# A change to a kernel

A Trainium2 kernel in raw Bass. Each change is traced through the code before it is run; then its result is given, and at the end why.

## The inputs

From the reference program:

~~~python
D_MODEL = 1024
BATCH = 1
SEQ = 2048
DEPTH = 1
GRID_W = 64
CTX_LEN = 256
MIX_W = D_MODEL
HEAD_DIM = 64
GDN_W = MIX_W // 2
HGRN_W = MIX_W - GDN_W
GDN_HEADS = GDN_W // HEAD_DIM
HGRN_HEADS = HGRN_W // HEAD_DIM
CONV_W = 3
CHUNK = 64
D_FF = 4 * D_MODEL
N_MOD = 6
EPS = 1e-6
LB_FLOOR = 1e-30
IN_SIZES = (3 * GDN_W, GDN_W, 4 * GDN_HEADS, HGRN_W, HGRN_W, HGRN_W, HGRN_W, HGRN_W)
N_IN = 4 * GDN_W + 4 * GDN_HEADS + 5 * HGRN_W
kernel_name = 'hybrid_gdn_hgrn2_prefix_dit'
_drawn_inputs = setup_inputs
def setup_inputs(seed: int = 0) -> dict:
    key = jax.random.key(seed)
    ks = jax.random.split(key, 20)
    nrm = lambda k, shape, s: jax.random.normal(k, shape, jnp.float32) * s
    x = nrm(ks[0], (BATCH, SEQ, D_MODEL), 1.0)
    c = nrm(ks[1], (BATCH, D_MODEL), 1.0)
    ctx = nrm(ks[2], (BATCH, CTX_LEN, D_MODEL), 1.0)
    c_ctx = nrm(ks[3], (D_MODEL,), 1.0)
    w_mod = nrm(ks[4], (DEPTH, D_MODEL, N_MOD * D_MODEL), D_MODEL ** -0.5)
    b_mod = nrm(ks[5], (DEPTH, N_MOD * D_MODEL), 0.02)
    norm1_g = 1.0 + nrm(ks[6], (DEPTH, D_MODEL), 0.05)
    norm2_g = 1.0 + nrm(ks[7], (DEPTH, D_MODEL), 0.05)
    w_in = nrm(ks[8], (DEPTH, D_MODEL, N_IN), D_MODEL ** -0.5)
    conv_w = nrm(ks[9], (DEPTH, CONV_W, 3 * GDN_W), CONV_W ** -0.5)
    a_log = jnp.log(jax.random.uniform(ks[10], (DEPTH, 2, GDN_HEADS), jnp.float32, 1.0, 16.0))
    dt_bias = jnp.log(jnp.expm1(jax.random.uniform(ks[11], (DEPTH, 2, GDN_HEADS), jnp.float32, 1e-3, 1e-1)))
    gdn_norm_g = 1.0 + nrm(ks[12], (DEPTH, HEAD_DIM), 0.05)
    hgrn_norm_g = 1.0 + nrm(ks[13], (DEPTH, HEAD_DIM), 0.05)
    lb_logits = nrm(ks[14], (DEPTH, 2, HGRN_W), 0.5)
    w_out = nrm(ks[15], (DEPTH, MIX_W, D_MODEL), MIX_W ** -0.5)
    w_mlp1 = nrm(ks[16], (DEPTH, D_MODEL, D_FF), D_MODEL ** -0.5)
    w_mlp2 = nrm(ks[17], (DEPTH, D_FF, D_MODEL), D_FF ** -0.5)
    final_g = 1.0 + nrm(ks[18], (D_MODEL,), 0.05)
    return {'x': x, 'c': c, 'ctx': ctx, 'c_ctx': c_ctx, 'w_mod': w_mod, 'b_mod': b_mod,
            'norm1_g': norm1_g, 'norm2_g': norm2_g, 'w_in': w_in, 'conv_w': conv_w,
            'a_log': a_log, 'dt_bias': dt_bias, 'gdn_norm_g': gdn_norm_g, 'hgrn_norm_g': hgrn_norm_g,
            'lb_logits': lb_logits, 'w_out': w_out, 'w_mlp1': w_mlp1, 'w_mlp2': w_mlp2, 'final_g': final_g}
def setup_inputs(seed=0):
    import zlib
    import numpy as np
    out = dict(_drawn_inputs(seed))
    spreads = {}
    factors = {'ctx': 6.992, 'c_ctx': 5.646, 'gdn_norm_g': 3.738, 'hgrn_norm_g': 4.815}
    for name, (base, spread) in spreads.items():
        noise = np.random.default_rng([zlib.crc32(name.encode()), seed]).standard_normal(out[name].shape)
        drawn = base * np.exp(spread * noise) if base else spread * noise
        out[name] = __import__('jax').numpy.asarray(drawn.astype(out[name].dtype))
    for name, factor in factors.items():
        out[name] = (out[name] * factor).astype(out[name].dtype)
    return out
~~~

## The kernel

This version passes the check below. Parts that the changes do not touch are left out, as marked.

~~~python
from contextlib import ExitStack
import numpy as np
import concourse.bass as bass
from concourse import mybir
from concourse.alu_op_type import AluOpType as ALU
F32 = mybir.dt.float32
F32R = mybir.dt.float32r
I32 = mybir.dt.int32
ACT = mybir.ActivationFunctionType
AX_X = mybir.AxisListType.X
ds = bass.ds
P = 128
# ... lines 13 to 15 left out
TOK = CTX + SEQ
HD = 64
HEADS = 8
PAIRS = HEADS // 2
GRID_W = 64
ROWS = SEQ // GRID_W
CH = 64
NCH = TOK // CH
# ... lines 24 to 29 left out
TB = 512
# ... lines 31 to 35 left out
K_INCL, K_EYE, K_L1T, K_LV, K_SEL, K_LAST = 3, 4, 5, 6, 16, 18
# ... lines 37 to 71 left out
def prime(eng, *sems):
    for s in sems:
        eng.sem_inc(s, 1)
M_SHIFT1, M_GATE1, M_SHIFT2, M_GATE2, M_XSHIFT = 0, 16, 24, 40, 48
def phase_front(nc, e):
# ... lines 77 to 80 left out
    with nc.cleanup_on_exit(), ExitStack() as ctx:
        def sb(n, s, dt=F32):
            return ctx.enter_context(nc.sbuf_tensor(n, s, dt))
        def sem(n):
            return nc.alloc_semaphore(name="n_" + n)
# ... lines 86 to 365 left out
def phase_project(nc, e):
    with ExitStack() as ctx:
        def sb(n, s, dt=F32):
            return ctx.enter_context(nc.sbuf_tensor(n, s, dt))
        def sem(n):
            return ctx.enter_context(nc.semaphore(n))
# ... lines 372 to 443 left out
        with nc.Block() as block:
            @block.sync
            def _(sp):
# ... lines 447 to 467 left out
                def store(m):
# ... lines 469 to 471 left out
                    for h in range(2):
                        d = e.skqv[t % 2 * HD:(t % 2 + 1) * HD, :, t // 2 * 2 + (1, 0, 2)[k] * PAIRS + h, :]
                        r = y[h * HD:(h + 1) * HD, :].rearrange("p (c t) -> p c t", t=CH)
                        sp.dma_start(d[:, 0:NCH, :], r).then_inc(y_out[m % 2], 16)
                        sp.dma_start(d[:, NCH:NCH + CCH, :], r[:, 0:CCH]).then_inc(y_out[m % 2], 16)
# ... lines 477 to 556 left out
            def _(pool):
# ... lines 558 to 563 left out
                for x in range(MC * KT):
# ... lines 565 to 579 left out
                    if k == KT - 1:
                        pool.sem_inc(m_acc, 1)
# ... lines 582 to 584 left out
            def _(act):
# ... lines 586 to 591 left out
                nc.scalar.activation(whi[:, 0].rearrange("p k (q r) -> p k q r", q=4),
                                     raw[:, 0, :, 0:AB_W].unsqueeze(2).to_broadcast([P, KT, 4, AB_W]), ACT.Copy).then_inc(w_hi, 1)
# ... lines 594 to 604 left out
                act.sem_inc(ab_a, 5)
# ... lines 606 to 639 left out
                for m in range(QKV):
# ... lines 641 to 661 left out
                    if m >= QK:
                        act.wait_ge(act_y, 5 * m + 5)
                        act.sem_inc(y_ready[m % 2], 1)
                def one_kind(kind, col, has, b):
                    bl = blocks_of(has)
                    n = len(bl)
                    with act.Fori(0, TILES // 2) as i:
                        for u in range(2):
# ... lines 670 to 698 left out
                            act.sem_inc(act_y, n)
                            if kind in ("ga", "hv", "gb"):
                                act.sem_inc(y_ready[u], 1)
                walk(one_kind)
            @block.vector
            def _(dve):
# ... lines 705 to 724 left out
                dve.memset(m[:, 0:AL:CH], 0.0).then_inc(ab_d, 1)
# ... lines 726 to 728 left out
                dve.memset(m[:, 0:AL:CH], 1.0).then_inc(ab_d, 1)
                dve.memset(m[:, CH - 1:AL:CH], 0.0).then_inc(ab_d, 1)
# ... lines 731 to 753 left out
                for m in range(QKV):
                    split(m % 2, m + 3)
                    conv(m, 0)
                    if 1 <= m <= QK:
# ... lines 758 to 760 left out
                        dve.sem_inc(y_ready[(m - 1) % 2], 1)
# ... lines 762 to 771 left out
                def one_kind(kind, col, has, b):
                    with dve.Fori(0, TILES // 2) as i:
                        for u in range(2):
# ... lines 775 to 777 left out
                            if kind in ("hff", "hfb"):
# ... lines 779 to 786 left out
                                dve.sem_inc(y_ready[u], 1)
                            if kind == "hq":
# ... lines 789 to 791 left out
                                dve.sem_inc(y_ready[u], 1)
# ... lines 793 to 799 left out
Q_GAM, Q_CN, Q_BETA, Q_KDEC, Q_EG, Q_EGO, Q_REST = range(7)
def at(i, n0, per, c):
    return n0 * per + c if i is None else i * per + (n0 * per + c)
# ... lines 803 to 812 left out
        last = dve.tensor_tensor_scan(sc[HD:P, h, a + 1:b], f[HD:P, h, a:b - 1], one[1], 1.0, ALU.mult, ALU.mult)
# ... lines 814 to 835 left out
def phase_gdn(nc, e):
    with nc.cleanup_on_exit(), ExitStack() as ctx:
        def sb(n, s, dt=F32):
            return ctx.enter_context(nc.sbuf_tensor(n, s, dt))
        def sem(n):
            return nc.alloc_semaphore(name=n)
        W = [2, PAIRS, CH]
        msk = sb("g_msk", [P, K_PAIR + 1 - K_INCL, P])
        rows = sb("g_rows", [72, 8, P])
        colq = sb("g_colq", [P, 7, NCH, 2, PAIRS])
        glq = sb("g_glq", [P, NCH, 2 * PAIRS])
# ... lines 847 to 853 stand in the diff
        kd, z, vn, o1, o, s, s1 = (sb("g_" + n, [P, *W]) for n in ("kd", "z", "vn", "o1", "o", "s", "s1"))
        carry = sb("g_carry", [1, 8])
        pa, pc, pb, pd = (ctx.enter_context(nc.psum_tensor("g_p" + n, [P, 2, *W], F32)) for n in "acbd")
        const_in, rows_in, turned, prep, prep_a = (sem("g_" + n) for n in ("const", "rows_in", "turned", "prep", "prep_a"))
        kqa_in, kvb_in, qb_in, grow_in, o_out, go = (sem("g_" + n) for n in ("kqa_in", "kvb_in", "qb_in", "grow_in", "oout", "go"))
        kkq_done, kv_turned, ks_done, qs_done = sem("g_kkq"), sem("g_kv"), sem("g_ks"), sem("g_qs")
        k_turned = sem("g_kt")
        tz_done, kdvn_done, amvn_done = sem("g_tz"), sem("g_kdvn"), sem("g_amvn")
        tx_done, pa_done, pred_done = sem("g_tx"), sem("g_pa"), sem("g_pred")
        tx_clear = sem("g_txc")
        tx2_done, pa2_done, pred2_done = sem("g_tx2"), sem("g_pa2"), sem("g_pred2")
        tx_ready, tx2_ready, tx_rest = sem("g_txr"), sem("g_txr2"), sem("g_txrest")
        nn_ready, tt_half, tt_init, am_ready, kd_ready = sem("g_nn"), sem("g_tth"), sem("g_tti"), sem("g_am"), sem("g_kd")
# ... lines 867 to 873 stand in the diff
        def wide(k):
            return slot(k).rearrange("p (g t) -> p g t", g=2).unsqueeze(2).to_broadcast([P, *W])
        def heads_first(t):
            return t.rearrange("p g (w y) t -> p y (g w) t", y=2)
# ... lines 878 to 883 left out
        def replace(eng, t, src, l):
            n = edge(l)
            for g in range(2):
                to = t[:, :, 2 * g:2 * g + 2, :].rearrange("p y w t -> p y (w t)")
                new = banks(src)[:, :, (2 * P + n) * g:(2 * P + n) * g + P]
                where = msk[:, K_LV + 2 * l + g - K_INCL:K_LV + 2 * l + g - K_INCL + 1, :].to_broadcast([P, 2, P]).bitcast(I32)
# ... lines 890 to 892 left out
        def col(t):
            return t.unsqueeze(3).to_broadcast([P, *W])
# ... lines 895 to 898 left out
        def steps(eng, first, body):
            first()
            body(None, 0, True, False, True)
            with eng.Fori(0, NCH - 2) as i:
                body(i, 1, True, True, True)
            body(None, NCH - 1, True, True, False)
            body(None, NCH, False, True, False)
        def steps_by_two(eng, first, body):
            first()
            body(None, 0, True, False, True)
            with eng.Fori(0, (NCH - 2) // 2) as i:
                body(i, 1, True, True, True)
                body(i, 2, True, True, True)
            body(None, NCH - 1, True, True, False)
            body(None, NCH, False, True, False)
        def by_two(i, n0, per, c):
            return n0 * per + c if i is None else i * (2 * per) + (n0 * per + c)
        def chunks(i, n):
            if i is None:
                return n, NCH + CCH - 1 - n
            return i + n, i * (-1) + (NCH + CCH - 1 - n)
        with nc.Block() as block:
            @block.sync
            def _(sp):
                prime(sp, o_out)
                def load_rows(i, n):
                    for g in range(2):
                        v = e.sgam[g][ds(chunks(i, n)[g], 1)].rearrange("c (a h) t -> h c a t", h=2)
                        for h in range(2):
                            sp.dma_start(grow[h * HD:(h + 1) * HD, g:g + 1],
                                         v[h].unsqueeze(0).to_broadcast([HD, 1, PAIRS, CH])).then_inc(grow_in, 16)
                def load_kqa(i, n):
                    for g in range(2):
                        src = e.skqv[:, ds(chunks(i, n)[g], 1), 0:2 * PAIRS]
                        sp.dma_start(kqa[:, g].rearrange("p (c j) a t -> p c (j a t)", c=1),
# ... lines 934 to 947 left out
                def first():
# ... lines 949 to 958 left out
                    sp.wait_ge(d_ready, 1)
                    load_rows(None, 1)
                def body(i, n):
                    if i is not None or n < NCH - 2:
                        sp.wait_ge(d_ready, at(i, n, 1, 2))
                        load_rows(i, n + 2)
                    if i is not None or n < NCH:
                        sp.wait_ge(kkq_done, at(i, n, 1, 1))
                        load_kqa(i, n + 1)
                    if i is not None or n > 1:
                        store(i, n - 2)
                    if i is not None or n < NCH:
                        if i is not None or n:
                            sp.wait_ge(ks_done, at(i, n, 1, 0))
                        load_kvb(i, n)
                        if i is not None or n:
                            sp.wait_ge(qs_done, at(i, n, 1, 0))
                        load_qb(i, n)
# ... lines 977 to 988 left out
                sp.wait_ge(o_out, 32 * NCH + 1)
            @block.tensor
            def _(pe):
                def to_tokens(out, l, r, straight=True):
                    for g in range(2):
                        for w in range(2):
                            for b in range(2):
                                for h in range(2):
                                    y = w if straight else w ^ h
                                    last = nc.tensor.matmul(out(halves(h), b, 2 * g + y), l(halves(b), g, 2 * w + h),
                                                            r(halves(b), g, 2 * w + h), start=True, stop=True)
                    return last
# ... lines 1001 to 1046 left out
                def part(t, first, second):
                    def view(r, y, a):
                        at = (first, second)[a // 2] + a % 2 * CH
                        return banks(t)[r, y, at:at + CH]
# ... lines 1051 to 1055 left out
                def side(t, w):
                    return lambda r, g, a: t[r, g, w, a, :]
                def chan(t, j):
                    return lambda r, g, a: t[r, g, j, a, :]
# ... lines 1060 to 1067 left out
                def first():
                    warm(4)
                    pe.wait_ge(rows_in, 16 * 8)
                    for j in range(8):
                        last = nc.tensor.transpose(
                            (pa, pc)[j // 4][:, 0].rearrange("p w a t -> p (w a t)")[:, 72 * (j % 4):72 * (j % 4) + 72],
# ... lines 1074 to 1078 left out
                    tot = pa[:, 1].rearrange("p w a t -> p (w a t)")
                    for d in range(2):
                        nc.tensor.matmul(tot[:, 144 * d:144 * d + 144], slot(K_SEL + d), colq[:, Q_GAM, :, d, :], start=True, stop=True)
                    nc.tensor.matmul(pc[:, 1].rearrange("p w a t -> p (w a t)")[:, 0:288], slot(K_PAIR),
                                     colq[:, Q_BETA], start=True, stop=True)
                    for d in range(2):
                        for h in range(2):
                            n = 2 * d + h
                            for b in range(2):
                                last = nc.tensor.matmul(
                                    pb[halves(b), 0].rearrange("p w a t -> p (w a t)")[:, 72 * n:72 * n + 72],
                                    slot(K_LAST + d)[:, halves(h)], colq[:, Q_GAM, :, d, b::2], start=True, stop=True)
                    last.then_inc(turned, 1)
                    warm(2)
                    pe.wait_ge(prep, 5)
                    pe.wait_ge(prep_a, 1)
                    gram(None, 0)
                    warm(3)
# ... lines 1097 to 1113 stand in the diff
                        turn(turned_at(pa, l), inverse(tt))
                        to_channels(straight(pa, l), tile(nn), inverse(tt)).then_inc(tx_done, 1)
                    def grown(l):
                        pe.wait_ge(tx_ready, at(i, n, 3, l + 1))
                        pe.wait_ge(tx_rest, at(i, n, 3, l + 1))
                        pe.sem_inc(go, 1)
                        to_tokens(straight(pa, l), by_head(turned_at(txs, l)), by_head(straight(txs, l))).then_inc(pa_done, 1)
                    def late_product(l):
                        pe.wait_ge(pred2_done, at(i, m, 3, l - 2))
                        pe.wait_ge(nn2_ready, at(i, m, 1, 1))
                        pe.sem_inc(go, 1)
                        turn(turned_at(pc, l), inverse(tt2))
                        to_channels(straight(pc, l), tile(nn2), inverse(tt2)).then_inc(tx2_done, 1)
                    def late_grown(l):
                        pe.wait_ge(tx2_ready, at(i, m, 2, l - 2))
                        pe.sem_inc(go, 1)
                        to_tokens(straight(pc, l), by_head(turned_at(txs2, l)), by_head(straight(txs2, l))).then_inc(pa2_done, 1)
                    def handed_grown():
                        pe.wait_ge(tx_ready, at(i, n, 3, 3))
# ... lines 1133 to 1138 stand in the diff
                        pe.wait_ge(kvb_in, at(i, n, 32, 32))
                        if c:
                            pe.wait_ge(o1_ready, at(i, m, 1, 1))
                        pe.sem_inc(go, 1)
                        turn(side(pd, 0), chan(kvb, 0), 1).then_inc(k_turned, 1)
                    def turn_values():
                        if c:
                            pe.wait_ge(vn_ready, at(i, m, 1, 1))
                        pe.sem_inc(go, 1)
                        turn(side(pb, 1), chan(kvb, 1)).then_inc(kv_turned, 1)
                    def ks():
                        pe.wait_ge(s_ready, at(i, m, 1, 1))
                        pe.wait_ge(o_ready, at(i, m, 1, 1))
                        pe.sem_inc(go, 1)
                        to_tokens(side(pb, 0), chan(kvb, 0), of_state).then_inc(ks_done, 1)
                    def qs():
                        pe.wait_ge(z_ready, at(i, m, 1, 1))
                        pe.wait_ge(qb_in, at(i, m, 32, 32))
                        pe.sem_inc(go, 1)
                        to_tokens(side(pd, 0), tile(qb), of_state, False).then_inc(qs_done, 1)
                    def tz():
                        pe.wait_ge(pred2_done, at(i, m, 3, 3))
# ... lines 1161 to 1166 stand in the diff
                    def amvn():
                        pe.wait_ge(amb_ready, at(i, m, 1, 1))
                        pe.wait_ge(vn_ready, at(i, m, 1, 1))
                        pe.sem_inc(go, 1)
                        back(side(pb, 0), tile(amb), tile(vn)).then_inc(amvn_done, 1)
# ... lines 1172 to 1195 left out
                    if c:
                        qs()
                        late_grown(4)
                    if a:
# ... lines 1200 to 1219 stand in the diff
                at = by_two
                def distances(i, n):
                    act.wait_ge(d_ready, at(i, n, 1, 1))
                    nc.scalar.activation(dd[:, :, :, :], dd[:, :, :, :], ACT.Abs).then_inc(abs_ready, 1)
                def decays(i, n):
                    act.wait_ge(abs_ready, at(i, n, 1, 1))
                    if i is not None or n:
                        act.wait_ge(nn_ready, at(i, n, 1, 0))
                    nc.scalar.activation(ee[:, :, :, :], dd[:, :, :, :], ACT.Exp, scale=-1.0).then_inc(exp_ready, 1)
                def first():
                    act.dma_start(msk[:, :, :], e.consts[:, K_INCL:K_PAIR + 1, :]).then_inc(const_in, 16)
                    for g in range(2):
                        act.dma_start(kqa[:, g].rearrange("p (c j) a t -> p c (j a t)", c=1),
# ... lines 1233 to 1254 left out
                def body(i, n, a, c, pre):
                    m = n - 1
                    def take(l):
                        act.wait_ge(tx_done, at(i, n, 3, l + 1))
                        nc.scalar.activation(needed(txs[:, 0:1], l), needed(pa[:, 0:1], l), ACT.Copy).then_inc(tx_ready, 1)
                    def late_take(l):
                        act.wait_ge(tx2_done, at(i, m, 2, l - 2))
                        nc.scalar.activation(needed(txs2[:, :], l), needed(pc[:, :], l), ACT.Copy).then_inc(tx2_ready, 1)
                    def keep_am():
                        act.wait_ge(am_ready, at(i, n, 1, 1))
                        if c:
                            act.wait_ge(amvn_done, at(i, n, 1, 0))
                        src = am[n % 2]
                        nc.scalar.activation(amb[:, :, 0:2, :], src[:, :, 0:2, :], ACT.Copy)
                        nc.scalar.activation(amb[halves(1), :, 2:4, :], src[halves(0), :, 2:4, :], ACT.Copy)
                        nc.scalar.activation(amb[halves(0), :, 2:4, :], src[halves(1), :, 2:4, :], ACT.Copy).then_inc(amb_ready, 1)
                    def hand_nn():
                        act.wait_ge(nn_ready, at(i, n, 1, 1))
                        if c:
                            act.wait_ge(tx2_done, at(i, m, 2, 2))
                        nc.scalar.activation(nn2[:, :, :, :], nn[:, :, :, :], ACT.Copy).then_inc(nn2_ready, 1)
                    def hand_tt():
                        act.wait_ge(pred_done, at(i, n, 2, 2))
                        if c:
                            act.wait_ge(tz_done, at(i, m, 1, 1))
                        nc.scalar.activation(tt2[:, :, :, :], tt[:, :, :, :], ACT.Copy).then_inc(tt2_ready, 1)
                    if a:
                        take(0)
                    if c:
                        late_take(3)
                    if pre:
                        distances(i, n + 1)
                        decays(i, n + 1)
                    if a:
                        take(1)
                    if c:
                        late_take(4)
                    if a:
                        hand_nn()
                        take(2)
                    if a:
                        hand_tt()
                        keep_am()
                steps_by_two(act, first, body)
# ... lines 1299 to 1304 stand in the diff
                    pool.wait_ge(grow_in, at(i, n, 64, 64))
# ... lines 1306 to 1318 stand in the diff
                def take_colb(i, n):
                    st = i + n if i is not None else n
                    nc.gpsimd.tensor_copy(colb[:, :, :, :].unsqueeze(2), colq[:, Q_KDEC:Q_REST, ds(st, 1)])
                    nc.gpsimd.tensor_copy(glb[:, :, :].rearrange("p g (o s) -> p o (g s)", o=1),
                                          glq[:, ds(st, 1)]).then_inc(colb_ready, 1)
                def first():
                    nc.gpsimd.memset(s[:, :, :, :], 0.0).then_inc(s_ready, 1)
                    nc.gpsimd.memset(txs[:, :, :, :, :], 0.0)
                    nc.gpsimd.memset(txs2[:, :, :, :, :], 0.0).then_inc(tx_clear, 1)
                    pool.wait_ge(prep, 5)
                    pool.wait_ge(const_in, 16)
# ... lines 1330 to 1346 stand in the diff
                        pool.wait_ge(colb_ready, at(i, m, 1, 1))
# ... lines 1348 to 1353 stand in the diff
                            pool.wait_ge(s1_ready, at(i, m, 1, 1))
                        take_colb(i, n)
                steps(pool, first, body)
            @block.vector
# ... lines 1358 to 1378 stand in the diff
                    for y, k in ((pa, Q_GAM), (pc, Q_BETA)):
                        v = y[:, 0].rearrange("p w a t -> p (w a t)")
                        for d in range(2):
# ... lines 1382 to 1387 left out
                    tot = pa[:, 1].rearrange("p w a t -> p (w a t)")
                    for d in range(2):
                        near = tot[:, 144 * d:144 * d + 144].rearrange("p (c a) -> p c a", a=PAIRS)
# ... lines 1391 to 1398 stand in the diff
                    context_scans(dve, e, 0, 5)
                def body(i, n, a, c, pre):
                    m = n - 1
                    def take_rest(i, n, l):
                        dve.wait_ge(tx_done, at(i, n, 3, l + 1))
                        dve.tensor_copy(needed(txs[:, 1:2], l), needed(pa[:, 1:2], l)).then_inc(tx_rest, 1)
                    def grow_block(l):
                        dve.wait_ge(pa_done, at(i, n, 2, l + 1))
                        dve.memset(carry[:, l:l + 1], 0.0)
                        replace(dve, tt, pa, l).then_inc(pred_done, 1)
                    def late_block(l):
                        dve.wait_ge(pa2_done, at(i, m, 3, l - 1))
                        dve.memset(carry[:, l:l + 1], 0.0)
                        replace(dve, tt2, pc, l).then_inc(pred2_done, 1)
                    def solved():
                        dve.wait_ge(tz_done, at(i, m, 1, 1))
                        dve.tensor_copy(vn[:, :, :, :], pb[:, :, 1]).then_inc(vn_ready, 1)
                    def handed_block():
                        dve.wait_ge(pa2_done, at(i, n, 3, 1))
                        dve.wait_ge(tt2_ready, at(i, n, 1, 1))
                        dve.memset(carry[:, 2:3], 0.0)
                        replace(dve, tt2, pc, 2).then_inc(pred2_done, 1)
                    def keys():
# ... lines 1422 to 1425 left out
                        dve.tensor_tensor(heads_first(kd), pd[:, :, 0], heads_first(col(colb[:, Q_KDEC - 3])), ALU.mult).then_inc(kd_ready, 1)
                    def residual():
                        dve.wait_ge(colb_ready, at(i, m, 1, 1))
                        dve.wait_ge(ks_done, at(i, m, 1, 1))
                        dve.tensor_tensor(heads_first(z), pb[:, :, 0], heads_first(col(colb[:, Q_EG - 3])), ALU.mult).then_inc(z_half, 1)
                    def residual_end():
                        dve.wait_ge(z_half, at(i, m, 1, 1))
                        dve.wait_ge(kv_turned, at(i, m, 1, 1))
                        dve.tensor_tensor(heads_first(z), heads_first(z), pb[:, :, 1], ALU.subtract).then_inc(z_ready, 1)
                    def carried():
                        dve.wait_ge(qs_done, at(i, m, 1, 1))
                        dve.tensor_tensor(heads_first(o1), pd[:, :, 0], heads_first(col(colb[:, Q_EGO - 3])), ALU.mult).then_inc(o1_ready, 1)
                    def state():
                        dve.wait_ge(kdvn_done, at(i, m, 1, 1))
                        dve.wait_ge(s1_ready, at(i, m, 1, 1))
                        dve.tensor_tensor(s[:, :, :, :], s1[:, :, :, :], pd[:, :, 1], ALU.add).then_inc(s_ready, 1)
# ... lines 1442 to 1450 left out
                    if i is None and n == NCH:
# ... lines 1452 to 1456 left out
                    if c:
                        late_block(3)
# ... lines 1459 to 1463 left out
                    if i is None and n == NCH:
                        context_scans(dve, e, 14, 16)
                    if a:
                        grow_block(1)
# ... lines 1468 to 1475 stand in the diff
                        solved()
# ... lines 1477 to 1488 stand in the diff
                    if a:
                        keys()
                steps_by_two(dve, first, body)
def phase_hgrn_context(nc, e):
    with ExitStack() as ctx:
        def sb(n, s, dt=F32):
            return ctx.enter_context(nc.sbuf_tensor(n, s, dt))
        def sem(n):
            return ctx.enter_context(nc.semaphore(n))
# ... lines 1498 to 1502 left out
        with nc.Block() as block:
            @block.vector
            def _(dve):
                dve.wait_ge(turned, 2)
                dve.tensor_copy(kt[:, 8:16, :].rearrange("p (b a) t -> p b (a t)", b=2), ps[:, 2:4, :]).then_inc(copied, 1)
                for j in range(4):
                    dve.wait_ge(summed, j + 1)
                    for lo, slot in ((0, j // 2), (HD, 1 - j // 2)):
                        last = dve.tensor_copy(e.delta[lo:lo + HD, slot, HB * (j % 2):HB * (j % 2) + HB, :].rearrange("p h d -> p (h d)"),
# ... lines 1512 to 1542 left out
def phase_hgrn_chunks(nc, e):
    with nc.cleanup_on_exit(), ExitStack() as ctx:
        def sb(n, s, dt=F32):
            return ctx.enter_context(nc.sbuf_tensor(n, s, dt))
        def sem(n):
            return nc.alloc_semaphore(name=n)
# ... lines 1549 to 1554 left out
        W = [HEADS, C2]
# ... lines 1556 to 1560 left out
        am, ax = (turns(n, [P, HEADS, HD]) for n in ("am", "ax"))
# ... lines 1562 to 1564 left out
        pf, pb = (ctx.enter_context(nc.psum_tensor(f"b_p{n}", [P, 2, HEADS, HD], F32)) for n in "fb")
        px = ctx.enter_context(nc.psum_tensor("b_px", [P, 2, HEADS, HD], F32))
        py = ctx.enter_context(nc.psum_tensor("b_py", [P, PAIRS, C2], F32))
        const_in, go, load_go, warm = sem("b_const"), sem("b_go"), sem("b_load_go"), sem("b_warm")
        f_in, k_in, q_in, v_in = ([[e.b_in[n][g], sem(f"b_{n}_in{g}1")] for g in range(2)] for n in "fkqv")
        v_turned, vt_ready, seed, a_seed = sems("v_turned"), sems("vt"), sems("seed"), sems("a_seed")
# ... lines 1571 to 1577 left out
        def at(i, j, per, c):
            return j * per + c if i is None else i * (2 * per) + (j * per + c)
# ... lines 1580 to 1615 left out
        with nc.Block() as block:
            @block.sync
            def _(sp):
# ... lines 1619 to 1631 left out
                def q_free(g, i, m):
                    if again(i, m):
                        sp.wait_ge(seed[g], at(i, m, 1, -1))
                        sp.sem_inc(load_go, 1)
                        sp.wait_ge(q_up[g], at(i, m, L2, 1 - 2 * L2))
                        sp.sem_inc(load_go, 1)
                def f_free(g, i, m):
                    if again(i, m):
                        sp.wait_ge(q_up[g], at(i, m, L2, 1 - 2 * L2))
                        sp.sem_inc(load_go, 1)
                        sp.wait_ge(k_up[g], at(i, m, L2, 1 - 2 * L2))
                        sp.sem_inc(load_go, 1)
                        sp.wait_ge(g_first[g], at(i, m, 1, -1))
                        sp.sem_inc(load_go, 1)
# ... lines 1646 to 1657 left out
                def v_rows(g, i, m):
                    if again(i, m):
                        sp.wait_ge(v_turned[g], at(i, m, 1, -1))
                        sp.sem_inc(load_go, 1)
                    sp.dma_start(vb[g][m % 2][:, :, :],
                                 e.shv[:, :, ds(place(g, i, m)[1], C2)].rearrange("a p t -> p a t")).then_inc(v_in[g][m % 2], 16)
                def k_free(g, i, m):
                    if again(i, m):
                        sp.wait_ge(kt_full[g], at(i, m, 1, -1))
                        sp.sem_inc(load_go, 1)
                        sp.wait_ge(km_up[g], at(i, m, L2, -L2))
                        sp.sem_inc(load_go, 1)
# ... lines 1670 to 1675 left out
                def past(g, i, j, l):
                    sp.wait_ge(level_done[g], at(i, j, L2, l + 1))
                    sp.sem_inc(load_go, 1)
# ... lines 1679 to 1746 left out
            def _(pe):
                lo, hi = slice(0, HD), slice(HD, P)
                def head(g, i, m):
# ... lines 1750 to 1758 left out
                    pe.sem_inc(go, 1)
# ... lines 1760 to 1762 left out
                    last.then_inc(seed[g], 1)
                def level(g, i, m, l):
# ... lines 1765 to 1775 left out
                    pe.sem_inc(go, 1)
# ... lines 1777 to 1782 left out
                def across(g, i, m):
# ... lines 1784 to 1788 left out
                    pe.sem_inc(go, 1)
# ... lines 1790 to 1793 left out
                def tail(g, i, m):
# ... lines 1795 to 1798 left out
                    pe.sem_inc(go, 1)
# ... lines 1800 to 1803 left out
                def sums(g, i, m):
# ... lines 1805 to 1808 left out
                    pe.sem_inc(go, 1)
# ... lines 1810 to 1819 left out
                    values(am[g][p], False).then_inc(o_half[g], 1)
                    pe.wait_ge(o_half[g], at(i, m, 1, 1))
                    pe.wait_ge(a_last[g], at(i, m, 1, 1))
                    pe.sem_inc(go, 1)
                    values(ax[g][p], True).then_inc(o_full[g], 1)
                    tail_space(pe, g, i, m, vt_ready, d_taken)
                    pe.sem_inc(go, 1)
# ... lines 1827 to 1833 left out
                def warm_up():
# ... lines 1835 to 1839 left out
                    pe.sem_inc(go, 1)
# ... lines 1841 to 1844 left out
                def body(i, j, a, c, pre):
                    for l in range(L2):
                        if a:
                            for g in range(2):
                                if l < NA:
                                    level(g, i, j, l)
                                else:
                                    across(g, i, j)
                        if c and l in (0, 2):
                            tail(l // 2, i, j - 1)
                        if c and l in (1, 3):
                            sums(l // 2, i, j - 1)
                        if pre and l in (4, 5):
                            head(l - 4, i, j + 1)
# ... lines 1859 to 1862 left out
            def _(act):
# ... lines 1864 to 1868 left out
                def head(g, i, m):
# ... lines 1870 to 1872 left out
                    act.wait_ge(seed[g], at(i, m, 1, 1))
                    nc.scalar.activation(am[g][p][:, :, :], px[:, 0, :, :], ACT.Copy).then_inc(a_seed[g], 1)
# ... lines 1875 to 1906 left out
                def body(i, j, a, c, pre):
                    for l in range(L2):
                        if a:
                            for g in range(2):
                                level(g, i, j, l)
                        if c and l in (0, 2):
                            tail(l // 2, i, j - 1)
                        if c and l in (1, 3):
                            outputs(l // 2, i, j - 1)
                        if pre and l in (3, 4):
                            keys(l - 3, i, j + 1)
                        if pre and l in (4, 5):
                            head(l - 4, i, j + 1)
# ... lines 1920 to 1964 left out
                def body(i, j, a, c, pre):
                    if not a:
                        return
                    for l in range(L2):
                        for g in range(2):
                            level(g, i, j, l)
                        if l + 2 <= L2:
                            for g in range(2):
                                products(g, i, j, l + 2)
                        if pre and l in (4, 5):
                            head(l - 4, i, j + 1)
                    for g in range(2):
                        total(g, i, j)
                steps(pool, first, body)
            @block.vector
            def _(dve):
                def attend(g, i, m, l):
                    p = m % 2
                    dve.wait_ge(level_done[g], at(i, m, L2, l + 1))
                    if l == 0:
                        dve.wait_ge(a_seed[g], at(i, m, 1, 1))
                    else:
                        dve.wait_ge(a_up[g], at(i, m, NA, l))
                    for which, y in ((1, pf[:, g]), (0, pb[:, g])):
                        where = msk[:, l, :].bitcast(I32).rearrange("p (b w s) -> p b w s", w=2, s=1 << l)[:, :, which, :]
                        n = HD >> l + 1
                        x = 4 * l + 2 * g + which
                        dve.memset(carry[:, x:x + 1], 0.0)
                        last = dve.copy_predicated(half(am[g][p][:, :, :], l, which),
                                                   where.unsqueeze(1).to_broadcast([P, HEADS, n, 1 << l]),
                                                   half(y, l, which))
                    last.then_inc(a_up[g], 1)
# ... lines 1997 to 2034 left out
                def body(i, j, a, c, pre):
                    for l in range(L2):
                        if a:
                            for g in range(2):
                                level(g, i, j, l)
                        if c and l in (1, 3):
                            tail(l // 2, i, j - 1)
                        if pre and l in (4, 5):
                            head(l - 4, i, j + 1)
                steps(dve, first, body)
def phase_hgrn_states(nc, e):
    NS = NC2 + NL2
    with ExitStack() as ctx:
        def sb(n, s, dt=F32):
            return ctx.enter_context(nc.sbuf_tensor("s_" + n, s, dt))
        def sem(n):
            return ctx.enter_context(nc.semaphore("s_" + n))
# ... lines 2052 to 2060 left out
        G, at = TB // CH, nc.sbuf_base
# ... lines 2062 to 2292 left out
def phase_merge(nc, e):
    G = TB // CH
    with ExitStack() as ctx:
        def sb(n, s, dt=F32):
            return ctx.enter_context(nc.sbuf_tensor(n, s, dt))
        def sem(n):
            return ctx.enter_context(nc.semaphore(n))
# ... lines 2300 to 2319 left out
        with nc.Block() as block:
# ... lines 2321 to 2366 left out
            def _(act):
# ... lines 2368 to 2388 left out
                act.dma_start(e.o_gate[:, :].rearrange("p (k d) -> p k d", k=KT),
                              e.sgate[0:KT, :].unsqueeze(0).to_broadcast([P, KT, P])).then_inc(gate_in, 16)
# ... lines 2391 to 2473 left out
def phase_out(nc, e):
    FC = FF // D
    with ExitStack() as ctx:
        def sb(n, s, dt=F32):
            return ctx.enter_context(nc.sbuf_tensor("o_" + n, s, dt))
        def sem(n):
            return ctx.enter_context(nc.semaphore("o_" + n))
# ... lines 2481 to 2486 left out
        pre = sb("pre", [P, 7, TB])
# ... lines 2488 to 2555 left out
        with nc.Block() as block:
            @block.sync
            def _(sp):
# ... lines 2559 to 2621 left out
                def h_store(i):
                    sp.wait_ge(h_joined, 4 * (i + 1))
                    sp.dma_start(e.sh[i // UPB][:, :, :, i % UPB * P:(i % UPB + 1) * P],
                                 pre[:, :, :].rearrange("p q (k j) -> p q k j", j=P)).then_inc(h_out, 16)
                def pre_load(t):
# ... lines 2627 to 2631 left out
                    for n in range(2):
                        sp.dma_start(pre[:, 0::2, :].rearrange("p (n h) c -> p n h c", n=2)[:, n], src[:, n]).then_inc(pre_in, 16)
                def pre_store(t):
                    sp.wait_ge(pre_joined, 4 * (t + 1))
                    sp.dma_start(e.sw2[t // 4][:, :, t % 4, :], pre[:, :, :]).then_inc(pre_out, 16)
                x_load(0)
                x_load(1)
                sp.dma_start(gate[:, :].rearrange("p (k d) -> p k d", k=KT),
                             e.sgate[3 * KT:4 * KT, :].unsqueeze(0).to_broadcast([P, KT, P])).then_inc(g2_in, 16)
                for i in range(N + 2):
                    last, first = i in LAST_OF, i - 1 in LAST_OF
                    for q in range(7):
# ... lines 2644 to 2670 left out
                        if q == 5 and i == M2 + 3:
                            sp.wait_ge(pre_gated, 64)
                            sp.dma_start(gate[:, :], e.final_g.unsqueeze(0).to_broadcast([P, D])).then_inc(gf_in, 16)
# ... lines 2674 to 2995 left out
def program(nc, a):
# ... lines 2997 to 3002 left out
    with ExitStack() as ctx:
        def dram(n, s):
            return nc.dram_tensor("scr_" + n, s, F32, kind="Internal").ap()
        def sb(n, s, dt=F32):
            return ctx.enter_context(nc.sbuf_tensor(n, s, dt))
# ... lines 3008 to 3054 left out
~~~

## The check

Each version is built for the chip and then run in the instruction-level simulator with its race detector on. The run must end, and the outputs must be finite and agree with the reference within bounds. A version can fail by a data race, a semaphore race, a deadlock, NaN or inf, wrong values, a read of memory that it has not written, or a refusal by the build. The simulator fills memory that was never written with NaN and refuses most reads of bytes that still belong to an earlier tile.

## Change 1, to the kernel above

~~~diff
--- before.py
+++ after.py
@@ -847,7 +847,8 @@
         kqa, kvb, qb = sb("g_kqa", [P, 2, 2, PAIRS, CH]), sb("g_kvb", [P, 2, 2, PAIRS, CH]), sb("g_qb", [P, *W])
         grow = sb("g_grow", [P, *W])
         cola, colb, glb = sb("g_cola", [P, 3, 2, PAIRS]), sb("g_colb", [P, 3, 2, PAIRS]), sb("g_glb", [P, 2, PAIRS])
-        dd, ee, ei, c1, c1e, c2 = (sb("g_" + n, [P, *W]) for n in ("dd", "ee", "ei", "c1", "c1e", "c2"))
+        dd, ee, ei = (sb("g_" + n, [P, *W]) for n in ("dd", "ee", "ei"))
+        c1, c1e, seed = (sb("g_" + n, [P, 2, PAIRS, CH // 2]) for n in ("c1", "c1e", "seed"))
         nn, nn2, tt, tt2, amb = (sb("g_" + n, [P, *W]) for n in ("nn", "nn2", "tt", "tt2", "amb"))
         am = [sb(f"g_am{p}", [P, *W]) for p in range(2)]
         txs, txs2 = sb("g_txs", [P, 2, *W]), sb("g_txs2", [P, 2, *W])
@@ -867,7 +868,8 @@
         nn2_ready, tt2_ready, amb_ready = sem("g_nn2"), sem("g_tt2"), sem("g_amb")
         z_half, z_ready, o1_ready, o_ready, s_ready = sem("g_zh"), sem("g_z"), sem("g_o1"), sem("g_o"), sem("g_s")
         vn_ready, exp_ready, s1_ready = sem("g_vn"), sem("g_exp"), sem("g_s1")
-        cola_ready, d_ready, abs_ready, c_half, c_ready = sem("g_cola"), sem("g_d"), sem("g_abs"), sem("g_ch"), sem("g_c")
+        cola_ready, d_ready, abs_ready, c_half = sem("g_cola"), sem("g_d"), sem("g_abs"), sem("g_ch")
+        kq_done, tt_pre = sem("g_kq"), sem("g_ttp")
         c1e_ready, ei_ready, colb_ready = sem("g_c1e"), sem("g_ei"), sem("g_colb")
         def slot(k):
             return msk[:, k - K_INCL, :]
@@ -1097,17 +1099,19 @@
                 def gram(i, n):
                     pe.wait_ge(kqa_in, at(i, n, 32, 32))
                     if i is not None or n:
+                        pe.wait_ge(am_ready, at(i, n, 1, 0))
+                    pe.sem_inc(go, 1)
+                    to_tokens(side(pc, 0), chan(kqa, 0), chan(kqa, 1)).then_inc(kq_done, 1)
+                    if i is not None or n:
                         pe.wait_ge(tx_ready, at(i, n, 3, 0))
                         pe.wait_ge(tx_rest, at(i, n, 3, 0))
                     pe.sem_inc(go, 1)
-                    to_tokens(side(pa, 0), chan(kqa, 0), chan(kqa, 0))
-                    to_tokens(side(pa, 1), chan(kqa, 0), chan(kqa, 1)).then_inc(kkq_done, 1)
+                    to_tokens(side(pa, 0), chan(kqa, 0), chan(kqa, 0)).then_inc(kkq_done, 1)
                 def body(i, n, a, c, pre):
                     m = n - 1
                     def product(l):
                         if l == 0:
                             pe.wait_ge(tt_init, at(i, n, 1, 1))
-                            pe.wait_ge(am_ready, at(i, n, 1, 1))
                         else:
                             pe.wait_ge(pred_done, at(i, n, 2, l))
                         pe.sem_inc(go, 1)
@@ -1133,6 +1137,8 @@
                         pe.wait_ge(tx_rest, at(i, n, 3, 3))
                         if c:
                             pe.wait_ge(pred2_done, at(i, m, 3, 3))
+                        if pre:
+                            pe.wait_ge(am_ready, at(i, n, 1, 2))
                         pe.sem_inc(go, 1)
                         to_tokens(straight(pc, 2), by_head(turned_at(txs, 2)), by_head(straight(txs, 2))).then_inc(pa2_done, 1)
                     def turn_keys():
@@ -1161,6 +1167,7 @@
                         pe.sem_inc(go, 1)
                         across(side(pb, 1), inverse(tt2), tile(z)).then_inc(tz_done, 1)
                     def kdvn():
+                        pe.wait_ge(vn_ready, at(i, m, 1, 1))
                         pe.wait_ge(o1_ready, at(i, m, 1, 1))
                         pe.sem_inc(go, 1)
                         keyed(side(pd, 1), tile(kd), tile(vn)).then_inc(kdvn_done, 1)
@@ -1200,20 +1207,23 @@
                         product(2)
                     if c:
                         tz()
-                    if a:
-                        turn_keys()
                     if pre:
                         gram(i, n + 1)
                     if a:
-                        handed_grown()
+                        turn_keys()
+                    if c:
+                        kdvn()
+                    if a:
                         turn_values()
                     if c:
                         amvn()
-                        kdvn()
+                    if a:
+                        handed_grown()
                 first()
                 body(None, 0, True, False, True)
-                with pe.Fori(0, NCH - 1) as i:
+                with pe.Fori(0, NCH - 2) as i:
                     body(i, 1, True, True, True)
+                body(None, NCH - 1, True, True, False)
                 body(None, NCH, False, True, False)
             @block.scalar
             def _(act):
@@ -1299,6 +1309,8 @@
             @block.gpsimd
             def _(pool):
                 def gaps(i, n):
+                    if i is not None or n:
+                        pool.wait_ge(tt_pre, at(i, n, 1, 0))
                     nc.gpsimd.tensor_copy(cola[:, :, :, :].unsqueeze(2), colq[:, 0:3, ds(i + n if i is not None else n, 1)])\
                         .then_inc(cola_ready, 1)
                     pool.wait_ge(cola_ready, at(i, n, 1, 1))
@@ -1306,13 +1318,29 @@
                     if i is not None or n:
                         pool.wait_ge(exp_ready, at(i, n, 1, 0))
                     nc.gpsimd.tensor_tensor(dd[:, :, :, :], grow[:, :, :, :], col(cola[:, Q_GAM]), ALU.subtract).then_inc(d_ready, 1)
+                def odd(t, g):
+                    return t[:, g, :, 1 - g::2]
                 def seeds(i, n):
-                    nc.gpsimd.tensor_tensor(c2[:, :, :, :], wide(K_EYE), col(cola[:, Q_BETA]), ALU.mult).then_inc(c_ready, 1)
-                    nc.gpsimd.tensor_tensor(c1[:, :, :, :], wide(K_L1T), col(cola[:, Q_CN]), ALU.mult).then_inc(c_half, 1)
+                    if i is not None or n:
+                        pool.wait_ge(c1e_ready, at(i, n, 1, 0))
+                    for g in range(2):
+                        own = slot(K_L1T)[:, g * CH + 1 - g:(g + 1) * CH:2].unsqueeze(1).to_broadcast([P, PAIRS, CH // 2])
+                        last = nc.gpsimd.tensor_tensor(c1[:, g], own, cola[:, Q_CN, g].unsqueeze(2).to_broadcast([P, PAIRS, CH // 2]),
+                                                       ALU.mult)
+                    last.then_inc(c_half, 1)
+                def diagonals(i, n):
+                    if i is not None or n:
+                        pool.wait_ge(tx_done, at(i, n, 3, 0))
+                        pool.wait_ge(tt2_ready, at(i, n, 1, 0))
+                    eye = slot(K_EYE)[:, 0:CH].unsqueeze(1).unsqueeze(1).to_broadcast([P, 2, PAIRS, CH])
+                    beta = cola[:, Q_BETA].rearrange("p g (w y) -> p y (g w)", y=2).unsqueeze(3).to_broadcast([P, 2, PAIRS, CH])
+                    nc.gpsimd.tensor_tensor(tt[:, :, :, :], eye, beta, ALU.mult).then_inc(tt_pre, 1)
                 def masked(i, n):
                     pool.wait_ge(c_half, at(i, n, 1, 1))
                     pool.wait_ge(exp_ready, at(i, n, 1, 1))
-                    nc.gpsimd.tensor_tensor(c1e[:, :, :, :], c1[:, :, :, :], ee[:, :, :, :], ALU.mult).then_inc(c1e_ready, 1)
+                    for g in range(2):
+                        last = nc.gpsimd.tensor_tensor(c1e[:, g], c1[:, g], odd(ee, g), ALU.mult)
+                    last.then_inc(c1e_ready, 1)
                     if i is not None or n:
                         pool.wait_ge(am_ready, at(i, n, 1, 0))
                     nc.gpsimd.tensor_tensor(ei[:, :, :, :], ee[:, :, :, :], wide(K_INCL), ALU.mult).then_inc(ei_ready, 1)
@@ -1330,17 +1358,12 @@
                     gaps(None, 0)
                     seeds(None, 0)
                     masked(None, 0)
+                    diagonals(None, 0)
                     pool.wait_ge(prep_a, 2)
                 def body(i, n, a, c, pre):
                     m = n - 1
                     if pre:
                         gaps(i, n + 1)
-                    if a:
-                        pool.wait_ge(tt_half, at(i, n, 1, 1))
-                        pool.wait_ge(c_ready, at(i, n, 1, 1))
-                        nc.gpsimd.tensor_tensor(tt[:, :, :, :], tt[:, :, :, :], heads_first(c2), ALU.add).then_inc(tt_init, 1)
-                    if pre:
-                        pool.wait_ge(tt_init, at(i, n, 1, 1))
                         seeds(i, n + 1)
                     if c:
                         pool.wait_ge(s_ready, at(i, m, 1, 1))
@@ -1348,6 +1371,7 @@
                         nc.gpsimd.tensor_tensor(s1[:, :, :, :], s[:, :, :, :], col(glb[:, :, :]), ALU.mult).then_inc(s1_ready, 1)
                     if pre:
                         masked(i, n + 1)
+                        diagonals(i, n + 1)
                     if a:
                         if c:
                             pool.wait_ge(o1_ready, at(i, m, 1, 1))
@@ -1358,21 +1382,31 @@
             def _(dve):
                 prime(dve, o_ready)
                 at = by_two
+                def odd_heads(t, g):
+                    return t[:, :, 2 * g:2 * g + 2, 1 - g::2]
+                def own_heads(t, g):
+                    return t[:, g].rearrange("p (w y) t -> p y w t", y=2)
                 def decay(i, n):
-                    dve.wait_ge(exp_ready, at(i, n, 1, 1))
                     dve.wait_ge(kkq_done, at(i, n, 1, 1))
                     dve.wait_ge(c1e_ready, at(i, n, 1, 1))
-                    if i is not None or n:
-                        dve.wait_ge(tt2_ready, at(i, n, 1, 0))
-                    dve.tensor_tensor(tt[:, :, :, :], pa[:, :, 0], heads_first(c1e), ALU.mult).then_inc(tt_half, 1)
+                    for g in range(2):
+                        last = dve.tensor_tensor(own_heads(seed, g), odd_heads(pa[:, :, 0], g), own_heads(c1e, g), ALU.mult)
+                    last.then_inc(tt_half, 1)
+                    dve.wait_ge(exp_ready, at(i, n, 1, 1))
                     if i is not None or n:
                         dve.wait_ge(nn2_ready, at(i, n, 1, 0))
                     dve.tensor_tensor(heads_first(nn), pa[:, :, 0], heads_first(ee), ALU.mult).then_inc(nn_ready, 1)
+                    dve.wait_ge(tt_half, at(i, n, 1, 1))
+                    dve.wait_ge(tt_pre, at(i, n, 1, 1))
+                    for g in range(2):
+                        last = dve.tensor_tensor(odd_heads(tt, g), odd_heads(tt, g), own_heads(seed, g), ALU.add)
+                    last.then_inc(tt_init, 1)
                 def attend(i, n):
                     dve.wait_ge(ei_ready, at(i, n, 1, 1))
+                    dve.wait_ge(kq_done, at(i, n, 1, 1))
                     if i is not None or n > 1:
                         dve.wait_ge(amb_ready, at(i, n, 1, -1))
-                    dve.tensor_tensor(heads_first(am[n % 2]), pa[:, :, 1], heads_first(ei), ALU.mult).then_inc(am_ready, 1)
+                    dve.tensor_tensor(heads_first(am[n % 2]), pc[:, :, 0], heads_first(ei), ALU.mult).then_inc(am_ready, 1)
                 def first():
                     dve.wait_ge(tx_clear, 1)
                     dve.wait_ge(turned, 1)
@@ -1391,8 +1425,8 @@
                         dve.tensor_tensor(colq[:, Q_REST, :, d, :], near, colq[:, Q_GAM, :, d, :], ALU.subtract)
                     mate = pc[:, 1].rearrange("p w a t -> p (w a t)")[:, 0:288].rearrange("p (c d a) -> p c d a", d=2, a=PAIRS)
                     dve.tensor_tensor(colq[:, Q_CN], colq[:, Q_BETA], mate, ALU.mult).then_inc(prep, 1)
+                    attend(None, 0)
                     decay(None, 0)
-                    attend(None, 0)
                     dve.memset(e.c_s[:, :, :], 1.0).then_inc(e.c_ones, 1)
                     dve.wait_ge(e.c_ones, 1)
                     dve.wait_ge(e.c_in["f"], 16)
@@ -1468,8 +1502,8 @@
                     if i is None and n == 0:
                         context_scans(dve, e, 9, 12)
                     if c:
+                        late_block(4)
                         carried()
-                        late_block(4)
                     if a:
                         take_rest(i, n, 2)
                     if c:
@@ -1477,12 +1511,13 @@
                     if i is None and n == NCH:
                         context_decays(dve, e)
                     if pre:
+                        attend(i, n + 1)
                         decay(i, n + 1)
-                        attend(i, n + 1)
+                    if c:
+                        state()
                     if a:
                         handed_block()
                     if c:
-                        state()
                         output()
                     if pre:
                         take_rest(i, n + 1, 0)
~~~

### Trace

1. Hunks in order.
- Buffers: `c1`, `c1e` halve to [P,2,4,32], `seed` is added at that size, `c2` goes.
- Semaphores: `c_ready` goes; `kq_done`, `tt_pre` arrive.
- PE `gram`: KQ goes to `pc[:, :, 0]` after `am_ready`, KK to `pa[:, :, 0]`; `product(0)` loses its `am_ready` wait.
- `handed_grown` gains an `am_ready` wait under `pre`; `kdvn` gains a `vn_ready` wait.
- PE order becomes `tz, gram, turn_keys, kdvn, turn_values, amvn, handed_grown`; the loop shrinks to `NCH - 2` trips plus a static `NCH - 1` with `pre` False.
- Pool: `gaps` waits `tt_pre`; `seeds` and `masked` work on half the columns; `diagonals` writes `tt`; the old `tt` add goes.
- DVE: `decay` builds `seed`, `nn`, then adds into `tt`; `attend` reads `pc`; `attend` precedes `decay`, `late_block(4)` precedes `carried`, `state` precedes `handed_block`.

2. Shapes and legality. `own` for g=0 is columns 1:64:2, for g=1 columns 64:128:2, 32 each, matching `odd(ee, g)` = `t[:, g, :, 1 - g::2]`. `own_heads(seed, g)` is [P,2,2,32]; so is `odd_heads(tt, g)`, with heads `2g:2g+2` in the (g w) order of `heads_first`. `beta` merges (g w) with strides 4 and 2, count 2 on w, giving stride 2 count 4. GpSimd operands are all SBUF; the `seed` multiply has one PSUM input, and `tt + seed` has two SBUF inputs, both over all partitions. SBUF use falls. The contents of `K_EYE` and `K_L1T` are left out; the old `wide(K_EYE)` had to hold a 64-wide diagonal in both partition halves, which agrees with the new `[:, 0:CH]`.

3. `pc` sharing. Can KQ of n+1 overwrite or collide with something unread? `pc[:, g]` is one 2 KiB bank, so both halves matter. In body n (c), `late_grown(4)` fills `pc` for m, `late_block(4)` reads it into `pred2_done`, and `tz` waits `pred2_done` 3(m+1) before `gram` on the same PE. `late_take(4)` was awaited by `late_grown(4)` through `tx2_ready`. At n=0, `pc` was last read by `attend(None, 0)`, and `am_ready` ≥ 1 closes it. After KQ, the next `pc` write is `handed_grown`, with `am_ready` ≥ n+2, which is `attend(n+1)`. Closed, at n=NCH-1 too, where no KQ is written and the `pred2_done` wait remains.

4. `product(0)` without `am_ready`. It overwrites `pa` and reads `nn` and `tt`. `tt_init` now comes from the DVE add, behind the `seed` multiply and the `nn` multiply. The Trainium skill says that VectorE's queue is strict FIFO, and its VectorE page that a next op waits for the pipe to empty, so the add's increment covers both `pa` reads and `nn`. The add's own read of `seed` has the `tt_half` wait that the same page demands for same-engine read after write.

5. `tt` writers. `diagonals(n+1)` waits `tx_done` 3(n+1), so all PE products of n have read `tt`, and `tt2_ready` n+1, so `hand_tt(n)` has copied it. `grow_block` finished before, through `pred_done` inside `hand_tt`. `decay(n+1)` waits `tt_pre` n+2. `cola` is protected by `gaps` waiting `tt_pre`.

6. The removed Pool wait on `tt_half` had also protected `c1e`. Does `masked(n+1)` overwrite `c1e` before `decay(n)` read it? It waits `exp_ready` n+2; `decays(n+1)` waits `nn_ready` n+1; `nn` follows the `seed` multiply on DVE. Closed by that chain. `c1` is covered by the new `c1e_ready` wait, `ei` by `am_ready`.

7. `pd` and `pb` after the reorder. `turn_keys` needs `o1_ready` m+1. `kdvn` needs `vn_ready`; `solved(m)` follows `keys(m)` on DVE, so `kd` is present. `keys(n)` reads `pd[:, :, 0]`, the bank `kdvn` writes, but `state` earlier on DVE waited `kdvn_done`. `state` reads `pd` while PE is on `pb` and `pc`; the next `pd` write, `qs(n)`, needs `z_ready` n+1, later on DVE than `state`. `turn_values` waits `vn_ready` and precedes `amvn`, so `output` meets no write.

8. Deadlock. Is `take_colb(n)` behind `diagonals(n+1)` a cycle? `diagonals(n+1)` needs `hand_tt(n)`, which needs `tz(m)`, which needs `z_ready` m+1, which needs `colb_ready` m+1, raised in Pool body n-1. `decay(n+1)` needs `tt_pre` from that same chain; `attend(n+1)` needs only `kq_done` n+2, `ei_ready`, and `keep_am(n-1)`. `handed_grown` needs `attend(n+1)`, earlier on DVE than `handed_block`. `late_block(4)` before `carried` needs `late_grown(4)`, which waits `tx2_ready`, not `o1`. No cycle.

9. Loop ends. The old PE loop ran `Fori(0, NCH - 1)` with `pre` True, so the last trip n=NCH-1 issued `gram(NCH)`, which waited `kqa_in` 32·NCH+32. The new static body has `pre` False, so the last `gram` is NCH-1, waiting 32·NCH. Does the sync engine still load chunk NCH? The unchanged lines read `if i is not None or n < NCH:` / `sp.wait_ge(kkq_done, at(i, n, 1, 1))` / `load_kqa(i, n + 1)`. At n=NCH-1 the condition holds; it waits `kkq_done` NCH, which `gram(NCH-1)` meets, and issues two DMAs, one per g, into `kqa` with `kqa_in` rising from 32·NCH to 32·NCH+32.

10. Who awaits these 32? In the printed lines, `kqa_in` is waited only in `gram`. The sync engine's final wait is `o_out` 32·NCH+1, on other DMAs. The Trainium skill, on DMA, says completion is not FIFO per issuing engine and that only the full count shows that the data landed. So no printed wait on `kqa_in` orders this load before the phase ends. The sync loop's own lines and some PE lines are left out; a `kqa_in` wait there cannot be excluded, but none was needed while `gram(NCH)` consumed the load.

11. Consequence. `phase_gdn` opens with `nc.cleanup_on_exit()` and takes its semaphores by `nc.alloc_semaphore`, so `kqa_in` appears to be cleaned up at the exit. The last increments are then unordered with that clear and with any reuse of the semaphore. Later, bytes of `kqa` may be reused by the next phase while the write is unordered: a data race, met after the clear. In simulated time the load is early and the values would not suffer, so only an ordering check sees it.

12. Weighing. Every compute hand-off closes; the riskiest, KQ in `pc`, closes by `am_ready` n+2 in `handed_grown`. The remaining fault is the orphaned `kqa` load of chunk NCH, present on every schedule, with its semaphore increment meeting the cleanup first. The forecast is a semaphore race, tempered by the hidden tail of the sync program and by the unprinted body of the cleanup.

Verdict before the run: it fails with a semaphore race (chance of passing: 36 in 100).

### Result

The version passed the check. It also gave the right result on a Trainium2 chip.

## Why change 1 passed

A near version failed with a data race:

~~~text
RaceCondition: Single-core race (core 0)
WRITE(g_cola) without proper synchronization with prior op READ(g_cola) which is Pool instruction #216, but this WRITE is only synchronized with Pool instructions through #212.
Prior Instruction I-8236 :  PL TensorTensor out=[dt.float32@g_tt_set:[[512, 128], [1, 512]]] in=[dt.float32@g_msk_set+128:[[2304, 128], [0, 2], [0, 4], [1, 64]], dt.float32@g_cola_set+16:[[24, 128], [1, 2], [2, 4], [0, 64]]] op=AluOpType.mult  update:S[g_ttp]++1
Current Instruction I-8238 :  PL TensorCopy wait:S[g_prep_a]>=2 out=[dt.float32@g_cola_set:[[24, 128], [1, 24]]] in=[dt.float32@g_colq_set+8:[[2016, 128], [288, 3], [1, 8]]]  update:S[g_cola]++1
~~~

From that version to this one:

~~~diff
--- before.py
+++ after.py
@@ -1222,6 +1222,7 @@
                 first()
                 body(None, 0, True, False, True)
-                with pe.Fori(0, NCH - 1) as i:
+                with pe.Fori(0, NCH - 2) as i:
                     body(i, 1, True, True, True)
+                body(None, NCH - 1, True, True, False)
                 body(None, NCH, False, True, False)
             @block.scalar
@@ -1309,4 +1310,6 @@
             def _(pool):
                 def gaps(i, n):
+                    if i is not None or n:
+                        pool.wait_ge(tt_pre, at(i, n, 1, 0))
                     nc.gpsimd.tensor_copy(cola[:, :, :, :].unsqueeze(2), colq[:, 0:3, ds(i + n if i is not None else n, 1)])\
                         .then_inc(cola_ready, 1)
@@ -1319,4 +1322,6 @@
                     return t[:, g, :, 1 - g::2]
                 def seeds(i, n):
+                    if i is not None or n:
+                        pool.wait_ge(c1e_ready, at(i, n, 1, 0))
                     for g in range(2):
                         own = slot(K_L1T)[:, g * CH + 1 - g:(g + 1) * CH:2].unsqueeze(1).to_broadcast([P, PAIRS, CH // 2])
~~~

The easiest place to break was `cola`. `diagonals` now reads `cola[:, Q_BETA]` after `masked`, as Pool's last reader, and `gaps(n+1)` overwrites `cola` next. The line that orders them is `pool.wait_ge(tt_pre, at(i, n, 1, 0))`; `tt_pre` is incremented by the `diagonals` multiply itself.

The near version lacked that line. Its message names the pair: I-8236 multiplies into `g_tt`, reads `g_cola` at offset 16 (`Q_BETA` is 2, times 8), and updates `S[g_ttp]`. I-8238 is the `TensorCopy` of `gaps(None, 1)`, holding only the wait `S[g_prep_a]>=2`. Pool was ordered through #212, while the read was #216.

The rule is the message's: program order on Pool does not count as an ordering, so a wait or an explicit drain must cover the read. In the old kernel, `seeds` did the last `cola` reads, and the `c_half` wait in `masked` covered both, since the `c1` multiply that raised it came second.

On a chip the near version's harm is not run. Both operands start at partition 0, and the Trainium skill's GPSIMD page has each core finish its share before the next instruction, so harm looks unlikely.

The trace in hindsight. Steps 9 to 12 carried the wrong forecast. The arithmetic in step 9 holds: `load_kqa(i, n + 1)` at n=NCH-1, if the sync loop runs that body, has no `gram(NCH)` to consume it. Step 10 still granted that a `kqa_in` wait may stand in the lines left out. Step 11 then used "no printed wait" as "no wait" and said the semaphore "appears to be cleaned up", without a printed body of `cleanup_on_exit`, and step 12 called the load a fault "present on every schedule". Nothing printed shows an unordered clear, and the check reported none; whether the load is awaited elsewhere is not shown.

Step 5 did name the deciding line, but gave it a clause: "`cola` is protected by `gaps` waiting `tt_pre`", without asking what order Pool gives without it.

Steps 8 and 9 missed the reason for the static PE body. With `pre` True at n=NCH-1, `handed_grown` would wait for `am_ready` NCH+1, while DVE's `attend` runs only for chunks 0 to NCH-1, so NCH increments. That would hang (not seen: the near version still had that loop, but what it reported is the race). The new `body(None, NCH - 1, True, True, False)` avoids it.

To carry over. When a change moves the last read of a reused Pool buffer past the wait that used to cover it, check that a wait or an explicit drain orders the next overwrite behind that read, such as a wait on a semaphore raised by that read or by a later Pool compute instruction. A wait that is merely not printed is no evidence of a race.
